# Rework of the memory cross-attention probability transposes, their copies to SBUF and the following V product, with retuned softmax and transpose slots in the self-attention schedule

A Trainium2 kernel in raw Bass, reviewed for correctness before it was run.

## The reference

~~~python
import math
import jax, jax.numpy as jnp
from jax import lax
import numpy as np
D_MODEL = 1024
BATCH = 1
SEQ = 256
DEPTH = 2
HEAD_DIM = 64
N_HEADS_DIFF = 4
N_HEADS_DIL = 6
N_HEADS_MOBA = 6
N_HEADS_MIX = N_HEADS_DIFF + N_HEADS_DIL + N_HEADS_MOBA
MIX_WIDTH = N_HEADS_MIX * HEAD_DIM
DIFF_HALF = HEAD_DIM // 2
ROPE_THETA = 500000.0
ROPE_FRACTION = 4
DILATED_PAIRS = ((128, 1), (512, 4), (2048, 16))
MOBA_BLOCK = 256
MOBA_TOPK = 3
MOBA_Q_CHUNK = 64
Q_BLOCK = 128
MEM_LEN = 256
N_HEADS_MEM = 4
MEM_WIDTH = N_HEADS_MEM * HEAD_DIM
D_FF = -(-(8 * D_MODEL) // (3 * 256)) * 256
EPS = 1e-6
kernel_name = "hymba_style_diff_dilated_moba_hybrid"
def rms_norm(x, w):
    xf = x.astype(jnp.float32)
    y = xf * lax.rsqrt(jnp.mean(xf * xf, axis=-1, keepdims=True) + EPS)
    return (y * w.astype(jnp.float32)).astype(x.dtype)
def rotary(x, positions, rot_dim):
    half = rot_dim // 2
    inv_freq = ROPE_THETA ** (-jnp.arange(half, dtype=jnp.float32) / half)
    ang = positions.astype(jnp.float32)[..., None] * inv_freq
    cos = jnp.cos(ang)[:, :, None, :]
    sin = jnp.sin(ang)[:, :, None, :]
    xr = x[..., :rot_dim].astype(jnp.float32)
    x1, x2 = xr[..., :half], xr[..., half:]
    rot = jnp.concatenate([x1 * cos - x2 * sin, x2 * cos + x1 * sin], axis=-1).astype(x.dtype)
    return jnp.concatenate([rot, x[..., rot_dim:]], axis=-1)
def diff_qk_prep(t, gain, positions):
    B, S, H, _ = t.shape
    t = t.reshape(B, S, 2 * H, DIFF_HALF)
    t = rotary(rms_norm(t, gain), positions, DIFF_HALF // ROPE_FRACTION)
    return t.reshape(B, S, H, 2, DIFF_HALF)
def diff_attention(q1, q2, k1, k2, v, lam):
    B, S, H, Dh = q1.shape
    scale = Dh ** -0.5
    key_idx = jnp.arange(S)
    def one_block(start):
        qs1 = lax.dynamic_slice_in_dim(q1, start, Q_BLOCK, axis=1)
        qs2 = lax.dynamic_slice_in_dim(q2, start, Q_BLOCK, axis=1)
        q_idx = start + jnp.arange(Q_BLOCK)
        mask = (key_idx[None, :] <= q_idx[:, None])[None, None]
        s1 = jnp.einsum('bqhd,bkhd->bhqk', qs1, k1, preferred_element_type=jnp.float32) * scale
        s2 = jnp.einsum('bqhd,bkhd->bhqk', qs2, k2, preferred_element_type=jnp.float32) * scale
        p1 = jax.nn.softmax(jnp.where(mask, s1, -jnp.inf), axis=-1)
        p2 = jax.nn.softmax(jnp.where(mask, s2, -jnp.inf), axis=-1)
        p = (p1 - lam * p2).astype(v.dtype)
        return jnp.einsum('bhqk,bkhd->bqhd', p, v)
    out = lax.map(one_block, jnp.arange(S // Q_BLOCK) * Q_BLOCK)
    return jnp.moveaxis(out, 0, 1).reshape(B, S, H, v.shape[-1])
def dilated_branch(q, k, v, window, dilation):
    B, S, H, D = q.shape
    W = window // dilation
    unit = dilation * W
    Sp = -(-S // unit) * unit
    nc = Sp // unit
    pad = Sp - S
    def to_blocks(t):
        t = jnp.pad(t, ((0, 0), (0, pad), (0, 0), (0, 0)))
        return t.reshape(B, nc, W, dilation, H, D)
    def with_prev(t):
        prev = jnp.pad(t, ((0, 0), (1, 0), (0, 0), (0, 0), (0, 0), (0, 0)))[:, :-1]
        return jnp.concatenate([prev, t], axis=2)
    qb = to_blocks(q)
    kw = with_prev(to_blocks(k))
    vw = with_prev(to_blocks(v))
    s = jnp.einsum('bcirhd,bcjrhd->bcrhij', qb, kw, preferred_element_type=jnp.float32) * (D ** -0.5)
    m_q = jnp.arange(nc)[:, None, None] * W + jnp.arange(W)[None, :, None]
    m_k = jnp.arange(nc)[:, None, None] * W + jnp.arange(2 * W)[None, None, :] - W
    delta = m_q - m_k
    valid = (delta >= 0) & (delta <= W) & (m_k >= 0)
    s = jnp.where(valid[None, :, None, None, :, :], s, -jnp.inf)
    lse = jax.nn.logsumexp(s, axis=-1)
    p = jnp.exp(s - lse[..., None]).astype(v.dtype)
    o = jnp.einsum('bcrhij,bcjrhd->bcirhd', p, vw).reshape(B, Sp, H, D)[:, :S]
    lse = jnp.transpose(lse, (0, 1, 4, 2, 3)).reshape(B, Sp, H)[:, :S]
    return o, lse
def dilated_mixture(q, k, v):
    outs, lses = [], []
    for window, dilation in DILATED_PAIRS:
        o, lse = dilated_branch(q, k, v, window, dilation)
        outs.append(o)
        lses.append(lse)
    w = jax.nn.softmax(jnp.stack(lses, axis=0), axis=0)
    o = jnp.sum(w[..., None] * jnp.stack(outs, axis=0).astype(jnp.float32), axis=0)
    return o.astype(v.dtype)
def moba_attention(q, k, v):
    B, S, H, D = q.shape
    scale = D ** -0.5
    Sp = -(-S // MOBA_BLOCK) * MOBA_BLOCK
    nblk = Sp // MOBA_BLOCK
    n_sel = min(MOBA_TOPK, nblk)
    pad = Sp - S
    kp = jnp.pad(k, ((0, 0), (0, pad), (0, 0), (0, 0)))
    vp = jnp.pad(v, ((0, 0), (0, pad), (0, 0), (0, 0)))
    kbt = kp.reshape(B, nblk, MOBA_BLOCK, H, D).transpose(0, 1, 3, 2, 4)
    vbt = vp.reshape(B, nblk, MOBA_BLOCK, H, D).transpose(0, 1, 3, 2, 4)
    k_mean = jnp.mean(kbt.astype(jnp.float32), axis=3)
    b_idx = jnp.arange(B)[:, None, None, None]
    h_idx = jnp.arange(H)[None, None, :, None]
    blk_ids = jnp.arange(nblk)
    def one_chunk(start):
        qs = lax.dynamic_slice_in_dim(q, start, MOBA_Q_CHUNK, axis=1)
        q_pos = start + jnp.arange(MOBA_Q_CHUNK)
        own = start // MOBA_BLOCK
        gate = jnp.einsum('bqhd,bnhd->bqhn', qs.astype(jnp.float32), k_mean)
        gate = jnp.where(blk_ids < own, gate, -jnp.inf)
        _, sel = lax.top_k(gate, n_sel)
        sel_valid = sel < own
        ks = kbt[b_idx, sel, h_idx]
        vs = vbt[b_idx, sel, h_idx]
        s_sel = jnp.einsum('bqhd,bqhnkd->bqhnk', qs, ks, preferred_element_type=jnp.float32) * scale
        s_sel = jnp.where(sel_valid[..., None], s_sel, -jnp.inf).reshape(B, MOBA_Q_CHUNK, H, n_sel * MOBA_BLOCK)
        k_own = lax.dynamic_slice_in_dim(kp, own * MOBA_BLOCK, MOBA_BLOCK, axis=1)
        v_own = lax.dynamic_slice_in_dim(vp, own * MOBA_BLOCK, MOBA_BLOCK, axis=1)
        own_pos = own * MOBA_BLOCK + jnp.arange(MOBA_BLOCK)
        s_own = jnp.einsum('bqhd,bkhd->bqhk', qs, k_own, preferred_element_type=jnp.float32) * scale
        s_own = jnp.where((own_pos[None, :] <= q_pos[:, None])[None, :, None, :], s_own, -jnp.inf)
        p = jax.nn.softmax(jnp.concatenate([s_sel, s_own], axis=-1), axis=-1).astype(v.dtype)
        p_sel = p[..., :n_sel * MOBA_BLOCK].reshape(B, MOBA_Q_CHUNK, H, n_sel, MOBA_BLOCK)
        p_own = p[..., n_sel * MOBA_BLOCK:]
        return (jnp.einsum('bqhnk,bqhnkd->bqhd', p_sel, vs)
                + jnp.einsum('bqhk,bkhd->bqhd', p_own, v_own))
    out = lax.map(one_chunk, jnp.arange(S // MOBA_Q_CHUNK) * MOBA_Q_CHUNK)
    return jnp.moveaxis(out, 0, 1).reshape(B, S, H, D)
def memory_cross_attention(h, mem_n, w_q, w_kv, w_o, q_gain, k_gain):
    B, S, _ = h.shape
    M = mem_n.shape[1]
    q = rms_norm((h @ w_q).reshape(B, S, N_HEADS_MEM, HEAD_DIM), q_gain)
    kv = (mem_n @ w_kv).reshape(B, M, 2, N_HEADS_MEM, HEAD_DIM)
    k = rms_norm(kv[:, :, 0], k_gain)
    v = kv[:, :, 1]
    s = jnp.einsum('bshd,bmhd->bhsm', q, k, preferred_element_type=jnp.float32) * (HEAD_DIM ** -0.5)
    p = jax.nn.softmax(s, axis=-1).astype(v.dtype)
    o = jnp.einsum('bhsm,bmhd->bshd', p, v).reshape(B, S, MEM_WIDTH)
    return o @ w_o
def swiglu(h, w_gate_up, w_down):
    gu = h @ w_gate_up
    g, u = gu[..., :D_FF], gu[..., D_FF:]
    return (jax.nn.silu(g) * u) @ w_down
def setup_inputs(seed: int = 0) -> dict:
    key = jax.random.key(seed)
    ks = iter(jax.random.split(key, 40))
    def nrm(shape, scale):
        return jax.random.normal(next(ks), shape, dtype=jnp.float32) * scale
    def gain(shape):
        return 1.0 + nrm(shape, 0.02)
    L = DEPTH
    return {
        "x": nrm((BATCH, SEQ, D_MODEL), 1.0),
        "mem": nrm((BATCH, MEM_LEN, D_MODEL), 1.0),
        "positions": jnp.broadcast_to(jnp.arange(SEQ, dtype=jnp.int32)[None, :], (BATCH, SEQ)),
        "norm_mix": gain((L, D_MODEL)),
        "w_in": nrm((L, D_MODEL, 3 * MIX_WIDTH), D_MODEL ** -0.5),
        "qn_diff": gain((L, DIFF_HALF)),
        "kn_diff": gain((L, DIFF_HALF)),
        "lambda_q1": nrm((L, DIFF_HALF), 0.1),
        "lambda_k1": nrm((L, DIFF_HALF), 0.1),
        "lambda_q2": nrm((L, DIFF_HALF), 0.1),
        "lambda_k2": nrm((L, DIFF_HALF), 0.1),
        "subln_diff": gain((L, HEAD_DIM)),
        "qn_dil": gain((L, HEAD_DIM)),
        "kn_dil": gain((L, HEAD_DIM)),
        "qn_moba": gain((L, HEAD_DIM)),
        "kn_moba": gain((L, HEAD_DIM)),
        "w_out": nrm((L, MIX_WIDTH, D_MODEL), MIX_WIDTH ** -0.5),
        "norm_cross": gain((L, D_MODEL)),
        "norm_mem": gain((L, D_MODEL)),
        "w_mq": nrm((L, D_MODEL, MEM_WIDTH), D_MODEL ** -0.5),
        "w_mkv": nrm((L, D_MODEL, 2 * MEM_WIDTH), D_MODEL ** -0.5),
        "qn_mem": gain((L, HEAD_DIM)),
        "kn_mem": gain((L, HEAD_DIM)),
        "w_mo": nrm((L, MEM_WIDTH, D_MODEL), MEM_WIDTH ** -0.5),
        "norm_ffn": gain((L, D_MODEL)),
        "w_gate_up": nrm((L, D_MODEL, 2 * D_FF), D_MODEL ** -0.5),
        "w_down": nrm((L, D_FF, D_MODEL), D_FF ** -0.5),
    }
def reference(x, mem, positions, norm_mix, w_in, qn_diff, kn_diff, lambda_q1, lambda_k1,
              lambda_q2, lambda_k2, subln_diff, qn_dil, kn_dil, qn_moba, kn_moba, w_out,
              norm_cross, norm_mem, w_mq, w_mkv, qn_mem, kn_mem, w_mo, norm_ffn,
              w_gate_up, w_down):
    B, S, _ = x.shape
    a_end = N_HEADS_DIFF
    b_end = N_HEADS_DIFF + N_HEADS_DIL
    rot = HEAD_DIM // ROPE_FRACTION
    for l in range(DEPTH):
        h = rms_norm(x, norm_mix[l])
        qkv = (h @ w_in[l]).reshape(B, S, 3, N_HEADS_MIX, HEAD_DIM)
        q, k, v = qkv[:, :, 0], qkv[:, :, 1], qkv[:, :, 2]
        lam_init = 0.8 - 0.6 * math.exp(-0.3 * l)
        lam = (jnp.exp(jnp.sum(lambda_q1[l].astype(jnp.float32) * lambda_k1[l].astype(jnp.float32)))
               - jnp.exp(jnp.sum(lambda_q2[l].astype(jnp.float32) * lambda_k2[l].astype(jnp.float32)))
               + lam_init)
        qa = diff_qk_prep(q[:, :, :a_end], qn_diff[l], positions)
        ka = diff_qk_prep(k[:, :, :a_end], kn_diff[l], positions)
        o_a = diff_attention(qa[:, :, :, 0], qa[:, :, :, 1], ka[:, :, :, 0], ka[:, :, :, 1],
                             v[:, :, :a_end], lam)
        o_a = rms_norm(o_a, subln_diff[l]) * (1.0 - lam_init)
        qb = rotary(rms_norm(q[:, :, a_end:b_end], qn_dil[l]), positions, rot)
        kb = rotary(rms_norm(k[:, :, a_end:b_end], kn_dil[l]), positions, rot)
        o_b = dilated_mixture(qb, kb, v[:, :, a_end:b_end])
        qc = rotary(rms_norm(q[:, :, b_end:], qn_moba[l]), positions, rot)
        kc = rotary(rms_norm(k[:, :, b_end:], kn_moba[l]), positions, rot)
        o_c = moba_attention(qc, kc, v[:, :, b_end:])
        mix = jnp.concatenate([o_a, o_b.astype(o_a.dtype), o_c.astype(o_a.dtype)], axis=2)
        x = x + mix.reshape(B, S, MIX_WIDTH) @ w_out[l]
        x = x + memory_cross_attention(rms_norm(x, norm_cross[l]), rms_norm(mem, norm_mem[l]),
                                       w_mq[l], w_mkv[l], w_mo[l], qn_mem[l], kn_mem[l])
        x = x + swiglu(rms_norm(x, norm_ffn[l]), w_gate_up[l], w_down[l])
    return x
_drawn_inputs = setup_inputs
def setup_inputs(seed=0):
    import zlib
    import numpy as np
    out = dict(_drawn_inputs(seed))
    spreads = {}
    factors = {'norm_mix': 2.747,
     'qn_diff': 6.413,
     'kn_diff': 6.077,
     'lambda_q1': 8.0,
     'subln_diff': 4.376,
     'qn_dil': 8.0,
     'kn_dil': 8.0,
     'qn_moba': 8.0,
     'kn_moba': 8.0,
     'norm_cross': 8.0,
     'norm_mem': 8.0,
     'qn_mem': 8.0,
     'kn_mem': 8.0,
     'norm_ffn': 2.97}
    for name, (base, spread) in spreads.items():
        noise = np.random.default_rng([zlib.crc32(name.encode()), seed]).standard_normal(out[name].shape)
        drawn = base * np.exp(spread * noise) if base else spread * noise
        out[name] = __import__('jax').numpy.asarray(drawn.astype(out[name].dtype))
    for name, factor in factors.items():
        out[name] = (out[name] * factor).astype(out[name].dtype)
    return out
~~~

## The kernel before

This version passed the check below.

Parts that the change does not touch are left out, as marked.

~~~python
import math
from contextlib import ExitStack
import numpy as np
import concourse.bass as bass
from concourse import mybir
P = 128
F32 = mybir.dt.float32
F32R = mybir.dt.float32r
I32 = mybir.dt.int32
ALU = mybir.AluOpType
ACT = mybir.ActivationFunctionType
AX_X = mybir.AxisListType.X
D = 1024
SEQ = 256
DEPTH = 2
HD = 64
HEADS = 16
DIFF, DIL, MOBA = 4, 6, 6
MEM_HEADS = 4
MEM_W = MEM_HEADS * HD
FF = 2816
EPS = 1e-6
THETA = 500000.0
T = SEQ // P
KC = D // P
HALF = KC // 2
NCHUNK = 3 * D // 512
FCH = FF // P
PAIRS = FCH // 2
RING = 3
U_QKV, U_MKV, U_OUT, U_MQ, U_MO, U_FFN = 0, 12, 14, 18, 20, 21
COLUMNS = (2, 0, 3, 1, 4, 5)
UNITS = U_FFN + 3 * PAIRS
FILLS = UNITS // RING
assert UNITS % RING == 0 and U_FFN % RING == 0
X_MIX, X_CROSS, X_FFN = range(3)
X_BUILDS = 3
G_MIX, G_MEM, G_CROSS, G_FFN = range(4)
SOFTMAXES = [(h, (h % 2) * HD + a * 32, 32) for h in range(DIFF) for a in range(2)]
SOFTMAXES += [(h, (h % 2) * HD, HD) for h in range(DIFF, HEADS)]
NS = len(SOFTMAXES)
DUOS = NS // 2
HEADS_OF = [(d,) if d < DIFF else (2 * d - DIFF, 2 * d - DIFF + 1) for d in range(DUOS)]
NEG = -1.0e30
ROT = (((2 * DIFF, 32, 4, 0, 0), (4, 64, 8, 4 * HD, 8)),
       ((2, 64, 8, 8 * HD, 8), (6, 64, 8, 10 * HD, 24)))
NROT = 40
# ... lines 48 to 52 left out
def trunk(nc, x, mem, w, gains, consts, out):
    with ExitStack() as ctx:
        def sb(name, shape, dt=F32):
            return ctx.enter_context(nc.sbuf_tensor(name, shape, dt))
        def signal(name, per_layer=1):
            return Signal(ctx.enter_context(nc.semaphore(name)), per_layer)
# ... lines 59 to 90 left out
        rs_row = qkv[:, 1, SEQ:2 * SEQ]
        m_probT = [qkv[:, 0, 512 * i:512 * i + 512] for i in range(4)]
        rope, rope_keys = (sb(n, [P, 2, 192]) for n in ("rope_queries", "rope_keys"))
        heads = qkv[:, :, 0:D]
# ... lines 95 to 139 left out
        ps = ctx.enter_context(nc.psum_tensor("ps", [P, 8, 512], F32))
# ... lines 141 to 157 left out
        s_lam_products = signal("lambda_products")
        s_cs = signal("angles_ready")
        s_sin = signal("sines_ready")
        s_memss = signal("mem_squares")
        s_memr = signal("mem_roots")
        s_out = signal("stored")
        s_rot = signal("rotary_gains_loaded")
        s_tab = signal("rotary_table_ready")
        s_mem = signal("mem_loaded")
        raw_in = [signal(f"raw_in{s}") for s in range(RING)]
        hi_done = [signal(f"hi_done{s}", FILLS) for s in range(RING)]
        lo_done = [signal(f"lo_done{s}", FILLS) for s in range(RING)]
        used = [signal(f"used{s}", FILLS) for s in range(RING)]
        summed = signal("summed", len(SUMS))
        x_new = signal("x_new", 3 * T * 2)
        ss_done = signal("ss_done", 4)
        rs_ready = signal("rs_ready", 2)
        t_ps = signal("t_ps", 4 * X_BUILDS)
        t_hi = signal("t_hi", 4 * X_BUILDS)
        t_lo = signal("t_lo", 4 * X_BUILDS)
        m_ps, m_hi, m_lo = (signal(n) for n in ("mem_transposed", "mem_hi", "mem_lo"))
        heads_ready = signal("heads_ready", 1)
        h_ps = signal("h_ps", 1)
        h_hi = signal("h_hi", 4)
        h_lo = signal("h_lo", 4)
        tile_done = signal("tile_done", NCHUNK + 1)
        proj_out = signal("proj_out", T * NCHUNK)
        mkv_out = signal("mkv_out", T)
        out0_done = signal("out0_done", 2)
        out0_added = signal("out0_added", 3)
        km_ready = signal("km_ready", 1)
        mq_sum = signal("mq_sum", 1)
        mq_out = signal("mq_out", T)
        sqr = signal("sqr", 4)
        reduced = signal("reduced", 4)
        scaled = signal("scaled", 4)
        roped = signal("roped", 2)
        roped_keys = signal("roped_keys", 2)
        qkT_ps = signal("qkT_ps", 8)
        qkT_first = signal("qkT_first", 4)
        qkT_second = signal("qkT_second", 4)
        scores = signal("scores", DUOS)
        nmax = signal("nmax", NS)
        probs = signal("probs", NS)
        combined = signal("combined", DIFF)
        divided = signal("divided", HEADS - DIFF)
        pT_ps = signal("pT_ps", HEADS)
        pT_out = signal("pT_out", HEADS)
        pv = signal("pv", HEADS)
        o_read = signal("o_read", 1)
        kmT_ps, kmT_out = signal("kmT_ps", 1), signal("kmT_out", 1)
        qmT_ps, qmT_out = signal("qmT_ps", T), signal("qmT_out", T)
        m_scores, m_max = (signal(n, 4) for n in ("m_scores", "m_max"))
        m_probs = signal("m_probs", 8)
        m_pT_act, m_pT_dve = signal("m_pT_act", 1), signal("m_pT_dve", 3)
        m_pT_ps, m_pv = (signal(n, 4) for n in ("m_pT_ps", "m_pv"))
        rz_wide, omT_ps, om_hi, om_lo = (signal(n, T) for n in ("rz_wide", "omT_ps", "om_hi", "om_lo"))
        rz_ready = signal("rz_ready", T)
        diag_ready, row_ps, row_out = (signal(n, 1) for n in ("diag_ready", "row_ps", "row_out"))
        gate_half = signal("gate_half")
        small_out = signal("small_out", FCH + 1)
        gu_done = signal("gu_done", FCH + 1)
        gate_done = signal("gate_done", FCH)
        silu_done = signal("silu_done", FCH)
        glu = signal("glu", FCH)
        act_hi = signal("act_hi", FCH)
        act_lo = signal("act_lo", FCH)
        down_even = signal("down_even", PAIRS)
        root_in = signal("root_in")
        root_out = signal("root_out")
        sub_sq, sub_var = signal("sub_squares", 1), signal("sub_variance", 1)
        km_sq, km_var = signal("key_squares", 1), signal("key_variance", 1)
        dve_chain = signal("dve_chain")
        pool_chain = signal("pool_chain")
        def rotary(part, rot, scratch):
            groups, width, half, col, at = rot
            y = qkv[:, :, part * D + col:part * D + col + groups * width]
            v = y.rearrange("p t (g w) -> p t g w", w=width)[:, :, :, 0:2 * half]
            size = T * groups * 2 * half
            m = [scratch[:, i, 0:size].rearrange("p (t g f) -> p t g f", t=T, f=2 * half) for i in range(2)]
            cos, sin = (tab[:, part, i, :, at:at + 2 * half].unsqueeze(2).to_broadcast((P, T, groups, 2 * half))
                        for i in range(2))
            lo, hi = slice(0, half), slice(half, 2 * half)
            return v, cos, sin, m, lo, hi
        def heads_of_half(part, half):
            return qkv[:, :, part * D + 512 * half:part * D + 512 * half + 512]
        def dmas_before_ffn(s, upto=U_FFN):
            return sum(1 for u in range(upto) if u % RING == s)
        per_layer_dmas = [dmas_before_ffn(s) + PAIRS * (2 if s < 2 else 1) for s in range(RING)]
        def raw_level(layer, u, pair=0):
            s = u % RING
            if u < U_FFN:
                n = dmas_before_ffn(s, u + 1)
            else:
                n = dmas_before_ffn(s) + (pair + 1) * (2 if s < 2 else 1)
            return 16 * (layer * per_layer_dmas[s] + n - (1 if s == 0 else 0))
        def fill(u, pair=0):
            return u // RING + pair
        def used_before(layer, u, pair=0):
            return used[u % RING].at(layer, fill(u, pair))
        def used_after(layer, u, pair=0):
            return used[u % RING].at(layer, fill(u, pair) + 1)
        def row_gains(layer, u):
            if not U_MKV <= u < U_OUT:
                return [(slice(0, 2048 if u // 2 != U_MQ // 2 else 4 * MEM_W), None)]
            return [(slice(512 * k, 512 * k + 512), g_rows[:, layer, G_MEM, 4 * (u - U_MKV) + k:4 * (u - U_MKV) + k + 1])
                    for k in range(4)]
        def chunk_of_x(layer, b, q, k):
            t, h = divmod(q, 2)
            norm = (G_MIX, G_CROSS, G_FFN)[b]
# ... lines 268 to 458 left out
        def _(act):
# ... lines 460 to 507 left out
            for layer in range(DEPTH):
# ... lines 509 to 592 left out
                for g in range(6, LAST + 1):
# ... lines 594 to 603 left out
                    for m in range(HEADS):
                        if g == T_AT[m]:
                            probT_out(m)
                    for e in range(4):
                        if g == QKT_AT[e]:
                            qkT_out(e)
                    for d in range(DUOS):
                        for b in range(2):
                            if g == S_AT[d] + EXPS_AFTER[d][b]:
                                exps(2 * d + b)
                    for e, i in enumerate(QK_CHUNKS):
# ... lines 615 to 675 left out
                query_out(1)
                act.wait_ge(m_pT_ps.sem, m_pT_ps.at(layer, 1))
                act.activation(m_probT[0], ps[:, M_PT_BANKS[0], :], ACT.Copy).then_inc(m_pT_act.sem, 1)
                queryT_out(1)
                split_hi(layer, U_MO)
# ... lines 681 to 733 left out
        def _(dve):
# ... lines 735 to 825 left out
            for layer in range(DEPTH):
# ... lines 827 to 1003 left out
                        take_root()
                        dve.tensor_copy(mem_r[:], ny[:, 0:T]).then_inc(s_memr.sem, 1)
                    if g == SUB_AT:
                        sub_norm()
                    for m in range(DIFF, HEADS):
                        if g == N_AT[m - DIFF]:
                            divide(m)
                    for e in range(3):
                        if g == HB_AT[e]:
                            heads_lo(e)
                    for u in range(3, DVE_LO):
                        if g == LO_AT[layer][u - 3]:
                            split_lo(layer, u)
                    for e in range(4):
                        if g == CHAIN_AT[layer][e]:
                            if e % 2:
                                norm_q(e // 2)
                            else:
                                norm_k(e // 2)
                    for n in range(3):
                        if g == 12 * (NCHUNK + 1) + 3 * n + 3:
                            add_out0(n // 2, n % 2)
                    if g == KM_AT:
                        mem_keys()
                heads_lo(3)
                def add_out(t, columns):
                    add_to_x(layer, 0, t, lambda t, c: OUT1_BANKS[t][c], columns=columns)
                def squares_of_second_tile():
                    dve.wait_ge(x_new.sem, x_new.at(layer, 4))
                    dve.tensor_tensor_reduce(sq[:, D:2 * D], xs[:, 1, :], xs[:, 1, :], 1.0, 0.0, ALU.mult, ALU.add, ss[:, 1:2])\
                       .then_inc(ss_done.sem, 1)
                def ask_q(t):
                    dve.wait_ge(ss_done.sem, ss_done.at(layer, t + 2))
                    dve.tensor_scalar(var_x[:, t:t + 1], ss[:, t:t + 1], EPS / D, EPS * EPS, ALU.mult, ALU.add)
                    dve.wait_ge(mq_out.sem, mq_out.at(layer, t + 1))
                    link(dve.tensor_tensor(om[:, t, :], qm[:, t, :], qm[:, t, :], ALU.mult))
                    link(dve.tensor_reduce(nh[:, 4 * t:4 * t + 4], om[:, t, :].rearrange("p (h d) -> p h d", d=HD), AX_X,
                                           ALU.add))
                    ask_root(dve.tensor_scalar(nv[:, 4 * t:4 * t + 4], nh[:, 4 * t:4 * t + 4], 1.0 / HD, var_x[:, t:t + 1],
                                               ALU.mult, ALU.add))
                def take_q(t):
                    take_root()
                    link(dve.tensor_scalar(qscale[:, t, :], ny[:, 4 * t:4 * t + 4], float(HD) ** -0.5, None, ALU.mult))
                def mem_max(i):
                    t, j = divmod(i, 2)
                    dve.wait_ge(m_scores.sem, m_scores.at(layer, i + 1))
                    link(dve.tensor_reduce(mx[:, j:j + 3:2, t], ps[:, i, :].rearrange("p (g n) -> p g n", g=2),
                                           AX_X, ALU.max))
                def mem_shift(i):
                    t, j = divmod(i, 2)
                    dve.scalar_tensor_tensor(nm[:, j:j + 3:2, t], mx[:, j:j + 3:2, t], -1.0,
                                             qscale[:, t, j:j + 3:2], ALU.mult, ALU.mult).then_inc(m_max.sem, 1)
                def mem_probT(i):
                    dve.wait_ge(m_pT_ps.sem, m_pT_ps.at(layer, i + 1))
                    dve.tensor_copy(m_probT[i], ps[:, M_PT_BANKS[i], :]).then_inc(m_pT_dve.sem, 1)
                def mem_rz(t):
                    dve.wait_ge(m_probs.sem, m_probs.at(layer, 4 * t + 4))
                    dve.reciprocal(rz[:, 0:MEM_HEADS, t], zs[:, 0:MEM_HEADS, t]).then_inc(rz_ready.sem, 1)
                def mem_rz_rows(t):
                    dve.wait_ge(omT_ps.sem, omT_ps.at(layer, t + 1))
                    link(dve.tensor_copy(om[:, t, :], ps[:, 2 * t, 0:SEQ]))
                def mem_hi(t):
                    dve.wait_ge(m_pv.sem, m_pv.at(layer, 2 * t + 2))
                    dve.tensor_tensor(thi[:, 4:6, t * P:(t + 1) * P],
                                      ps[:, MEM_T_BANKS[t], 0:SEQ].rearrange("p (j n) -> p j n", j=2),
                                      om[:, t, :].rearrange("p (j n) -> p j n", j=2), ALU.mult).then_inc(om_hi.sem, 1)
                def mem_scale(t):
                    heads_of_t = ps[:, MEM_T_BANKS[t], 0:SEQ]
                    link(dve.tensor_tensor(heads_of_t, heads_of_t, om[:, t, :], ALU.mult))
                def mem_lo(t):
                    dve.wait_ge(om_hi.sem, om_hi.at(layer, t + 1))
                    tok = slice(t * P, (t + 1) * P)
                    dve.tensor_tensor(tlo[:, 4:6, tok], ps[:, MEM_T_BANKS[t], 0:SEQ].rearrange("p (j n) -> p j n", j=2),
                                      thi[:, 4:6, tok].bitcast(F32), ALU.subtract).then_inc(om_lo.sem, 1)
                add_out(0, (0, 1))
                for q in range(2):
                    x_lo(layer, X_CROSS, q)
                split_lo(layer, U_MQ)
                add_out(1, (0,))
                split_lo(layer, U_MQ + 1)
                x_lo(layer, X_CROSS, 2)
                ask_q(0)
                add_out(1, (1,))
                mem_max(0)
                take_q(0)
                mem_shift(0)
                mem_max(1)
                mem_shift(1)
                x_lo(layer, X_CROSS, 3)
                squares_of_second_tile()
                ask_q(1)
                mem_rz(0)
                mem_probT(1)
                mem_max(2)
                take_q(1)
                mem_shift(2)
                mem_max(3)
                mem_shift(3)
                mem_rz_rows(0)
                mem_hi(0)
                mem_probT(2)
                mem_rz(1)
                mem_probT(3)
                mem_scale(0)
                mem_lo(0)
                mem_rz_rows(1)
                mem_hi(1)
                mem_scale(1)
                mem_lo(1)
# ... lines 1113 to 1194 left out
        def _(pe):
# ... lines 1196 to 1205 left out
            def products(layer, u, tiles, acc, chunks=4, k0=0, first=False, last=False, built=None, done=True, cols=512):
# ... lines 1207 to 1228 left out
                return ins
            def warm_up(n, bank=7):
                for _ in range(n):
                    pe.matmul(ps[:, bank, 0:P], ones[:], ones[:], start=True, stop=True)
            pe.wait_ge(s_ones.sem, 1)
            warm_up(WARM[0])
            pe.wait_ge(s_starter.sem, 16)
            for layer in range(DEPTH):
                build_x(layer, X_MIX, 0 if layer == 0 else 1)
                if layer == 0:
                    warm_up(WARM[1])
                def piece(u, t, part, acc, k0, first, last, sources=(thi, tlo), split=None):
                    s = u % RING
# ... lines 1242 to 1434 left out
                for g in range(LAST + 1):
# ... lines 1436 to 1459 left out
                    for m in range(HEADS):
                        if g == T_AT[m]:
                            transpose_p(m)
                    for e in range(4):
                        if g == QKT_AT[e]:
                            transpose_qk(e)
                    for e in range(N_BUILD):
                        if g == HB_AT[e]:
                            build_heads(e)
                    if g < FILLERS:
                        filler(g)
                    elif g < FILLERS + 3 * len(OUT1_EARLY):
                        (c, t), part = OUT1_EARLY[(g - FILLERS) // 3], (g - FILLERS) % 3
                        out1_half(c, t, part, 0)
                for c in range(2):
                    for part in range(3):
                        ins = out1_half(c, 0, part, 1)
                    ins.then_inc(summed.sem, 1)
                pe.wait_ge(km_ready.sem, km_ready.at(layer, 1))
                for j in range(2):
                    for t in range(T):
                        a = j * SEQ + t * P
                        ins = pe.transpose(ps[:, 3, a:a + P], kvm[:, t, j * P:(j + 1) * P], ident)
                ins.then_inc(kmT_ps.sem, 1)
                for part in range(2):
                    out0_piece(1, 1, part)
                for q in range(2):
                    build_x(layer, X_CROSS, q)
                out0_piece(1, 1, 2)
                for part in range(3):
                    out1_half(0, 1, part, 1)
                def transpose_pair(src, t, bank, col, sig):
                    for j in range(2):
                        ins = pe.transpose(ps[:, bank, col + j * P:col + (j + 1) * P], src[:, t, j * P:(j + 1) * P], ident)
                    ins.then_inc(sig.sem, 1)
                def query(t, h):
                    ins = products(layer, U_MQ + h, (t,), lambda t, _: ps[:, QM_BANKS[t], 0:MEM_W], k0=4 * h,
                                   first=h == 0, last=h == 1, done=False, cols=MEM_W,
                                   built=(t_hi, t_lo, 4 * X_CROSS + 2 * t + h + 1))
                    if t == 1:
                        ins.then_inc(used[(U_MQ + h) % RING].sem, 1)
                    elif h == 1:
                        ins.then_inc(mq_sum.sem, 1)
                def mem_score(t):
                    pe.wait_ge(qmT_out.sem, qmT_out.at(layer, t + 1))
                    for i in (2 * t, 2 * t + 1):
                        base = (i % 2) * HD
                        for j in range(2):
                            ins = pe.matmul(ps[:, i, 256 * j:256 * j + 256],
                                            qmT[base:base + HD, j, t * P:(t + 1) * P], kmT[base:base + HD, j, :],
                                            start=True, stop=True)
                        ins.then_inc(m_scores.sem, 1)
                def mem_transpose_p(i):
                    if i == 2:
                        pe.wait_ge(m_pT_act.sem, m_pT_act.at(layer, 1))
                    for a in range(0, 512, P):
                        if a % 256 == 0:
                            pe.wait_ge(m_probs.sem, m_probs.at(layer, 2 * i + a // 256 + 1))
                        ins = pe.transpose(ps[:, M_PT_BANKS[i], a:a + P], prob[i][:, a:a + P], ident)
                    ins.then_inc(m_pT_ps.sem, 1)
                def mem_weigh_v_duo(t):
                    if t == 0:
                        pe.wait_ge(m_pT_act.sem, m_pT_act.at(layer, 1))
                    pe.wait_ge(m_pT_dve.sem, m_pT_dve.at(layer, 2 * t + 1))
                    for j in range(2):
                        for k in range(T):
                            for i in range(2):
                                g = 2 * j + i
                                v = kvm[:, k, MEM_W + g * HD:MEM_W + (g + 1) * HD]
                                ins = pe.matmul(ps[i * HD:(i + 1) * HD, MEM_T_BANKS[t], j * P:(j + 1) * P], v,
                                                m_probT[2 * t + i][:, 256 * j + k * P:256 * j + (k + 1) * P],
                                                start=(k == 0), stop=(k == T - 1))
                                if j == k == 1:
                                    ins.then_inc(m_pv.sem, 1)
                def mo_acc(t, c):
                    return ps[:, 2 * t + c, :]
                def output(t, columns, parts):
                    s = U_MO % RING
                    final = (1, 2)[t]
                    if t == 0:
                        pe.wait_ge(hi_done[s].sem, hi_done[s].at(layer, fill(U_MO) + 1))
                    pe.wait_ge(om_hi.sem, om_hi.at(layer, t + 1))
                    tok = slice(t * P, (t + 1) * P)
                    for c in columns:
                        for part in parts:
                            x_part, w_part = ((thi, whi), (thi, wlo), (tlo, whi))[part]
                            if t == c == 0 and part == 1:
                                pe.wait_ge(lo_done[s].sem, lo_done[s].at(layer, fill(U_MO) + 1))
                            if c == 0 and part == 2:
                                pe.wait_ge(om_lo.sem, om_lo.at(layer, t + 1))
                            for k in range(2):
                                a = k * D + 512 * c
                                ins = pe.matmul(mo_acc(t, c), x_part[:, 4 + k, tok], w_part[s][:, a:a + 512],
                                                start=part == k == 0, stop=part == final and k == 1)
                        if final not in parts:
                            continue
                        if (1, t, c) in SUMS:
                            ins.then_inc(summed.sem, 1)
                        else:
                            ins.then_inc(used[s].sem, 1)
                for part in range(3):
                    out1_half(1, 1, part, 0)
                query(0, 0)
                build_x(layer, X_CROSS, 2)
                query(0, 1)
                out1_half(1, 1, 0, 1)
                out1_half(1, 1, 1, 1, (0,))
                pe.wait_ge(mq_out.sem, mq_out.at(layer, 1))
                transpose_pair(qm, 0, MEM_T_BANKS[0], 0, qmT_ps)
                out1_half(1, 1, 1, 1, (1,))
                out1_half(1, 1, 2, 1)
                pe.wait_ge(kmT_out.sem, kmT_out.at(layer, 1))
                mem_score(0)
                build_x(layer, X_CROSS, 3)
                for h in range(2):
                    query(1, h)
                mem_transpose_p(0)
                pe.wait_ge(mq_out.sem, mq_out.at(layer, 2))
                transpose_pair(qm, 1, MEM_T_BANKS[1], 0, qmT_ps)
                mem_transpose_p(1)
                mem_score(1)
                mem_weigh_v_duo(0)
                pe.wait_ge(rz_wide.sem, rz_wide.at(layer, 1))
                transpose_pair(om, 0, 0, 0, omT_ps)
                warm_up(2, M_PT_BANKS[0])
                mem_transpose_p(2)
                output(0, (0,), (0,))
                mem_transpose_p(3)
                output(0, (1,), (0,))
                pe.wait_ge(rz_wide.sem, rz_wide.at(layer, 2))
                transpose_pair(om, 1, 2, 0, omT_ps)
                mem_weigh_v_duo(1)
                output(0, (0, 1), (2,))
                output(0, (0, 1), (1,))
                output(1, (0,), (0, 1, 2))
                build_x(layer, X_FFN, 0)
                output(1, (1,), (0,))
                build_x(layer, X_FFN, 2)
                build_x(layer, X_FFN, 1)
                output(1, (1,), (1, 2))
                def rs_of_tokens():
                    pe.wait_ge(diag_ready.sem, diag_ready.at(layer, 1))
                    pe.matmul(ps[:, 4, 0:SEQ], ones[:], rs_diag, start=True, stop=True).then_inc(row_ps.sem, 1)
                def gate_up(pair, b):
                    s = (U_FFN + b) % RING
                    pe.wait_ge(hi_done[s].sem, hi_done[s].at(layer, fill(U_FFN + b, pair) + 1))
                    if not_first(pair) or b:
                        if not_first(pair):
                            pe.wait_ge(gu_done.sem, gu_done.at(layer, pair * 2 + b - 1))
                        for j in range(2):
                            bank = 2 * b + j
                            for k in range(KC):
                                a = (2 * k + j) * P
                                pe.matmul(ps[:, bank, :], whi[s][:, a:a + P], both[:, :, k, :], start=(k == 0), stop=False)
                            if not not_first(pair) and j == 0:
                                rs_of_tokens()
                            if j == 0:
                                pe.wait_ge(lo_done[s].sem, lo_done[s].at(layer, fill(U_FFN + b, pair) + 1))
                            for k in range(KC):
                                a = (2 * k + j) * P
                                ins = pe.matmul(ps[:, bank, 0:256], wlo[s][:, a:a + P], thi[:, k, :], start=False,
                                                stop=(k == KC - 1))
                            if j == 0 and last_chunk(pair, b):
                                ins.then_inc(gate_half.sem, 1)
                        ins.then_inc(used[s].sem, 1)
                        return
                    halves = (range(0, 4), range(4, KC))
                    steps = [(part, half) for half in halves for part in range(3)]
                    for part, chunks in steps:
                        if part == 0:
                            pe.wait_ge(t_hi.sem, t_hi.at(layer, 4 * X_FFN + 2 + 2 * (chunks[0] > 0)))
                        if part == 1:
                            pe.wait_ge(lo_done[s].sem, lo_done[s].at(layer, fill(U_FFN + b, pair) + 1))
                        if part == 2:
                            pe.wait_ge(t_lo.sem, t_lo.at(layer, 4 * X_FFN + 2 + 2 * (chunks[0] > 0)))
                        w_part, x_part = ((whi, thi), (wlo, thi), (whi, tlo))[part]
                        for j in range(2):
                            apart = part == 2 and chunks[0] > 0
                            acc = ps[:, 2 * b + j, 256:512] if apart else ps[:, 2 * b + j, 0:256]
# ... lines 1639 to 1641 left out
                                ins = pe.matmul(acc, w_part[s][:, a:a + P], x_part[:, k, :],
                                                start=opens and k == chunks[0], stop=(k == KC - 1 and part > 0))
                        if part == 0 and chunks[0] == 0:
                            build_x(layer, X_FFN, 3)
                    ins.then_inc(used[s].sem, 1)
                def down(pair, b, first=False, last=False):
                    s = (U_FFN + 2) % RING
                    if b == 0:
                        pe.wait_ge(lo_done[s].sem, lo_done[s].at(layer, fill(U_FFN + 2, pair) + 1))
                    pe.wait_ge(act_lo.sem, act_lo.at(layer, pair * 2 + b + 1))
                    for t in range(T):
                        for c in range(2):
                            a = b * D + c * 512
                            acc = ps[:, 4 + 2 * c + t, :]
                            tok = slice(t * P, (t + 1) * P)
                            if last and layer + 1 < DEPTH and t == c == 1:
                                build_x(layer + 1, X_MIX, 0)
                            pe.matmul(acc, ahi[b][:, tok], whi[s][:, a:a + 512], start=first, stop=False)
                            pe.matmul(acc, ahi[b][:, tok], wlo[s][:, a:a + 512], start=False, stop=False)
                            ins = pe.matmul(acc, alo[b][:, tok], whi[s][:, a:a + 512], start=False, stop=last)
                            if last and (2, t, c) in SUMS:
                                ins.then_inc(summed.sem, 1)
                    ins.then_inc((down_even.sem, used[s].sem)[b], 1)
                gate_up(0, 0)
                gate_up(0, 1)
                down(0, 0, first=True)
                with pe.Fori(1, PAIRS - 1) as i:
                    gate_up(i, 0)
                    down(i - 1, 1)
                    gate_up(i, 1)
                    down(i, 0)
                gate_up(PAIRS - 1, 0)
                down(PAIRS - 2, 1)
                gate_up(PAIRS - 1, 1)
                down(PAIRS - 1, 0)
                down(PAIRS - 1, 1, last=True)
FILLERS = 12 * (NCHUNK + 1) + 9
OUT1_EARLY = ((0, 0), (1, 0), (0, 1))
WARM = (8, 3)
FIRST_ORDER = (0, 2, 1, 3)
FIRST_AT = (2, 4)
FIRST_PIECES = tuple((h, t, part) for h in range(2) for t, part in ((0, 0), (0, 1), (1, 0), (0, 2), (1, 2), (1, 1)))
TABLE_AT = 14
QK_CHUNKS = (0, 1, 2, 3)
CHAIN_AT = ((14, 25, 41, 53), (14, 26, 45, 53))
LO_AT = [[6 * (u - 2) + 1 for u in range(3, U_MQ)] for _ in range(DEPTH)]
LO_AT[0][7 - 3], LO_AT[0][9 - 3], LO_AT[0][10 - 3] = 37, 46, 50
HI_AT = [[6 * (u - 2) for u in range(3, U_MQ)] for _ in range(DEPTH)]
HI_AT[0][9 - 3] = 44
QKT_DVE_AT = ((None, None, None, 71), (32, 43, None, 71))
QKT_AT = (32, 43, 64, 71)
COMBINE_AFTER = (4, 3, 4, 7)
S_AT = (45, 46, 54, 54, 66, 69, 73, 77, 82, 86)
SCORES_AT = (45, 45, 54, 54, 66, 69, 73, 77, 81, 86)
EXPS_AFTER = ((1, 2), (1, 1), (1, 2), (3, 4), (1, 2), (1, 2), (1, 2), (1, 1), (2, 2), (1, 2))
T_AT = (54, 55, 66, 69, 71, 73, 77, 77, 79, 79, 84, 84, 87, 87, 92, 92)
V_AT = (69, 69, 69, 71, 77, 77, 79, 79, 81, 81, 86, 86, 92, 92, 97, 97)
V_CHUNKS = (4, 5)
SUMS = [(0, 0, 0), (0, 0, 1), (1, 0, 0), (1, 0, 1), (1, 1, 0), (2, 0, 0), (2, 0, 1), (2, 1, 0)]
SUB_AT = 76
STORES = ((0, 0, 512), (0, 512, 1024), (1, 0, 512), (1, 512, 768), (1, 768, 1024))
MEM_AT = (19, 20, 21, 22)
MEM_SQ_AT = 40
HB_AT = (81, 81, 90)
KM_AT = 94
N_BUILD = 1
N_AT = (69, 70, 72, 74, 76, 78, 80, 80, 85, 85, 89, 90)
LAM_AT = 20
MEM_ROOT_AT = 52
LAST = max(FILLERS + 3 * len(OUT1_EARLY) - 1, V_AT[-1])
PROJ_BANKS = (6, 7, 5)
X_BANKS = {X_MIX: (0, 1, 2, 3), X_CROSS: (0, 1, 2, 3), X_FFN: (6, 7, 4, 5)}
FFN_ORDER = (0, 2, 1, 3)
MKV_BANKS = (7, 5)
MEM_BANKS = (0, 1, 2, 3)
OUT0_BANKS = (7, 5, 6, 7)
QM_BANKS = (4, 6)
MEM_T_BANKS = (5, 7)
M_PT_BANKS = (4, 0, 4, 6)
OUT1_BANKS = ((5, 4), (6, 7))
H_BANKS = (6, 4, 3, 0)
PT_BANKS = (2, 2, 2, 2, 2, 2, 2, 3, 2, 3, 2, 4, 2, 4, 2, 1)
H_CHUNKS = (0, 2, 4, 6)
QKT_BANKS = ((0, 1), (3, 4), (3, 4), (0, 1))
SCORE_BANKS = 2 * (0, 1, 3, 4) + (NS - 8) // 2 * (0, 1)
DVE_LO = U_MQ
HALF_DUO = DIFF + (8 - DIFF) // 2
def pv_place(m):
    return (3, (m % 8) * HD) if m < 12 else (0, (m - 12) * HD)
def proj_bank(i, t):
    return PROJ_BANKS[(T * i + t) % 3]
N_SMALL = 3 * HD + 4 * 32
N_TABLE = 6 * P
N_ROWS = DEPTH * 4 * KC
N_STARTER = P + N_ROWS + NROT + T
N_TURN = 2 * DEPTH * (NROT + 3)
def not_first(pair):
    return not isinstance(pair, int) or pair > 0
def last_chunk(pair, b):
    return isinstance(pair, int) and pair == PAIRS - 1 and b == 1
ROOT_STEP = 64.0 / 9.0
ROOT_SCALE = ROOT_STEP ** 6
def lam_init(layer):
    return 0.8 - 0.6 * math.exp(-0.3 * layer)
def split_two_pi():
    parts, left = [], 2.0 * math.pi
    for bits in (5, 13, 21):
        c = math.floor(left * 2.0 ** bits) / 2.0 ** bits
        parts.append(c)
        left -= c
    return parts + [left]
TWO_PI = split_two_pi()
# ... lines 1754 to 1765 left out
def freq_table():
    parts = [THETA ** (-np.arange(half, dtype=np.float32) / np.float32(half)) for half in (4, 4, 8, 8, 8, 8)]
    return np.tile(np.concatenate(parts).astype(np.float32), (P, 1))
WEIGHTS = ("w_in", "w_out", "w_mq", "w_mkv", "w_mo", "w_gate_up", "w_down")
GAINS = ("norm_mix", "norm_mem", "norm_cross", "norm_ffn")
SMALL = ("subln_diff", "qn_mem", "kn_mem", "lambda_q1", "lambda_k1", "lambda_q2", "lambda_k2")
def kernel(**inputs):
# ... lines 1773 to 1776 left out
    def put(name, a):
        a = np.ascontiguousarray(a)
        arrays[f"in_{name}"] = a
        return nc.dram_tensor(f"in_{name}", a.shape, mybir.dt.from_np(a.dtype), kind="ExternalInput").ap()
# ... lines 1781 to 1783 left out
    def unrotated(kind):
        cols = []
        for n, half in zip(kinds, (4, 8, 8)):
            a = np.array(inputs[f"{kind}_{n}"])
            a[:, 0:2 * half] = 1.0
            cols.append(np.tile(a, (1, P // a.shape[1])))
# ... lines 1790 to 1797 left out
    rot = np.tile(rot.reshape(1, -1), (P, 1))
# ... lines 1799 to 1805 left out
    out = nc.dram_tensor("out", (1, SEQ, D), F32, kind="ExternalOutput").ap()
# ... lines 1807 to 1810 left out
~~~

## The change

The change shortens the chain from the last memory softmax to its product with V. The fourth transposed probability tile is handed over in two halves: the PE signals after two of its four transposes, the vector engine copies 256 columns at a time, and the V product for the first head pair starts before the second half has been copied. The signals `m_pT_ps` and `m_pT_dve` grow by one count per layer to match. Two warm-up matmuls are dropped, and one pair of exponentials and one probability transpose move to later slots.

~~~diff
--- before.py
+++ after.py
@@ -208,10 +208,10 @@
         kmT_ps, kmT_out = signal("kmT_ps", 1), signal("kmT_out", 1)
         qmT_ps, qmT_out = signal("qmT_ps", T), signal("qmT_out", T)
         m_scores, m_max = (signal(n, 4) for n in ("m_scores", "m_max"))
         m_probs = signal("m_probs", 8)
-        m_pT_act, m_pT_dve = signal("m_pT_act", 1), signal("m_pT_dve", 3)
-        m_pT_ps, m_pv = (signal(n, 4) for n in ("m_pT_ps", "m_pv"))
+        m_pT_act, m_pT_dve = signal("m_pT_act", 1), signal("m_pT_dve", 4)
+        m_pT_ps, m_pv = signal("m_pT_ps", 5), signal("m_pv", 4)
         rz_wide, omT_ps, om_hi, om_lo = (signal(n, T) for n in ("rz_wide", "omT_ps", "om_hi", "om_lo"))
         rz_ready = signal("rz_ready", T)
         diag_ready, row_ps, row_out = (signal(n, 1) for n in ("diag_ready", "row_ps", "row_out"))
         gate_half = signal("gate_half")
@@ -1054,9 +1054,14 @@
                     dve.scalar_tensor_tensor(nm[:, j:j + 3:2, t], mx[:, j:j + 3:2, t], -1.0,
                                              qscale[:, t, j:j + 3:2], ALU.mult, ALU.mult).then_inc(m_max.sem, 1)
                 def mem_probT(i):
                     dve.wait_ge(m_pT_ps.sem, m_pT_ps.at(layer, i + 1))
-                    dve.tensor_copy(m_probT[i], ps[:, M_PT_BANKS[i], :]).then_inc(m_pT_dve.sem, 1)
+                    if i < 3:
+                        dve.tensor_copy(m_probT[i], ps[:, M_PT_BANKS[i], :]).then_inc(m_pT_dve.sem, 1)
+                        return
+                    dve.tensor_copy(m_probT[i][:, 0:256], ps[:, M_PT_BANKS[i], 0:256]).then_inc(m_pT_dve.sem, 1)
+                    dve.wait_ge(m_pT_ps.sem, m_pT_ps.at(layer, 5))
+                    dve.tensor_copy(m_probT[i][:, 256:512], ps[:, M_PT_BANKS[i], 256:512]).then_inc(m_pT_dve.sem, 1)
                 def mem_rz(t):
                     dve.wait_ge(m_probs.sem, m_probs.at(layer, 4 * t + 4))
                     dve.reciprocal(rz[:, 0:MEM_HEADS, t], zs[:, 0:MEM_HEADS, t]).then_inc(rz_ready.sem, 1)
                 def mem_rz_rows(t):
@@ -1515,14 +1520,18 @@
                     for a in range(0, 512, P):
                         if a % 256 == 0:
                             pe.wait_ge(m_probs.sem, m_probs.at(layer, 2 * i + a // 256 + 1))
                         ins = pe.transpose(ps[:, M_PT_BANKS[i], a:a + P], prob[i][:, a:a + P], ident)
+                        if i == 3 and a == P:
+                            ins.then_inc(m_pT_ps.sem, 1)
                     ins.then_inc(m_pT_ps.sem, 1)
                 def mem_weigh_v_duo(t):
                     if t == 0:
                         pe.wait_ge(m_pT_act.sem, m_pT_act.at(layer, 1))
                     pe.wait_ge(m_pT_dve.sem, m_pT_dve.at(layer, 2 * t + 1))
                     for j in range(2):
+                        if t == j == 1:
+                            pe.wait_ge(m_pT_dve.sem, m_pT_dve.at(layer, 4))
                         for k in range(T):
                             for i in range(2):
                                 g = 2 * j + i
                                 v = kvm[:, k, MEM_W + g * HD:MEM_W + (g + 1) * HD]
@@ -1580,9 +1589,8 @@
                 mem_score(1)
                 mem_weigh_v_duo(0)
                 pe.wait_ge(rz_wide.sem, rz_wide.at(layer, 1))
                 transpose_pair(om, 0, 0, 0, omT_ps)
-                warm_up(2, M_PT_BANKS[0])
                 mem_transpose_p(2)
                 output(0, (0,), (0,))
                 mem_transpose_p(3)
                 output(0, (1,), (0,))
@@ -1692,10 +1700,10 @@
 QKT_AT = (32, 43, 64, 71)
 COMBINE_AFTER = (4, 3, 4, 7)
 S_AT = (45, 46, 54, 54, 66, 69, 73, 77, 82, 86)
 SCORES_AT = (45, 45, 54, 54, 66, 69, 73, 77, 81, 86)
-EXPS_AFTER = ((1, 2), (1, 1), (1, 2), (3, 4), (1, 2), (1, 2), (1, 2), (1, 1), (2, 2), (1, 2))
-T_AT = (54, 55, 66, 69, 71, 73, 77, 77, 79, 79, 84, 84, 87, 87, 92, 92)
+EXPS_AFTER = ((1, 2), (1, 1), (3, 3), (3, 4), (1, 2), (1, 2), (1, 2), (1, 1), (2, 2), (1, 2))
+T_AT = (54, 57, 66, 69, 71, 73, 77, 77, 79, 79, 84, 84, 87, 87, 92, 92)
 V_AT = (69, 69, 69, 71, 77, 77, 79, 79, 81, 81, 86, 86, 92, 92, 97, 97)
 V_CHUNKS = (4, 5)
 SUMS = [(0, 0, 0), (0, 0, 1), (1, 0, 0), (1, 0, 1), (1, 1, 0), (2, 0, 0), (2, 0, 1), (2, 1, 0)]
 SUB_AT = 76
~~~

## The check

The check is the build for the chip, then a run in the instruction-level simulator with its race detector on. The run must end, and the outputs must be finite and agree with the reference within bounds. The ways it can end:

A. it passes
B. a data race: two accesses to the same memory (SBUF, PSUM or DRAM) that nothing orders, a PSUM bank conflict among them
C. a semaphore race: a wait that different increments can meet, or an increment or clear that is not ordered with a wait and can change what the wait sees
D. deadlock or hang: instructions wait on each other for ever, whether the build finds the cycle, the simulator stops, or the run times out
E. NaN or inf turns up in an output or on the way
F. wrong values: finite, but they differ from the reference by more than the check allows
G. a read of memory that was never written or still holds another tile's data, or an access out of bounds
H. the build refuses the kernel: no space, an operand or instruction that the hardware rules do not allow, or a check of the builder such as low-precision accumulation
I. the chip stops the program with an error

## The review, before the run

**PSUM bank 6, the fourth probability transpose.** `M_PT_BANKS = (4, 0, 4, 6)`, so `mem_transpose_p(3)` writes all four 128-column blocks into bank 6.

- After the second block, `if i == 3 and a == P: ins.then_inc(m_pT_ps.sem, 1)` raises the count to 4.
- The PE's only wait before block `a = 256` is `m_probs.at(layer, 8)`, which ACT raises.
- On that fourth count the vector engine starts `dve.tensor_copy(m_probT[i][:, 0:256], ps[:, M_PT_BANKS[i], 0:256])`.
- Nothing makes the PE's blocks at 256 and 384 wait for this copy. The copy's result, `m_pT_dve` = 3, is first awaited in `mem_weigh_v_duo(1)`, after all four transposes.
- Nothing makes the copy wait for those blocks either. Only the second copy waits for count 5.

`mem_rz(1)` precedes `mem_probT(3)` on the vector engine and already waits for `m_probs` 8. The PE therefore has no remaining wait between blocks 128 and 256, and it can be writing columns 256:512 while the copy reads 0:256. Both accesses cover all 128 partitions of one bank.

The bytes are disjoint, but the Trainium skill's PSUM page says a PE write and a VectorE read of one bank and quadrant collide even at disjoint columns. Ordering has to be by bank, or by bank and quadrant. The old code signalled only after block 384, so it had no such overlap.

The rest of the visible kernel hands PSUM over by whole bank:
- `m_scores` fires after both 256-column halves.
- `mem_hi` waits for both `m_pv` increments.
- `gate_half` separates two different banks.

This is the only visible place where an engine reads half a bank while the PE may still be filling the other half.

**Counts.**
- `m_pT_ps` gets 1+1+1+2 = 5 per layer. The waits are 1 (ACT) and 2, 3, 4, 5 (DVE).
- `m_pT_dve` gets 1+1+2 = 4. The waits are 1, 3 and 4.
- Both match the new `per_layer` values, so layer 1 starts at the right base. Each semaphore has one incrementing engine working in order, so no wait can be met by the wrong increment.

**SBUF `m_probT[3]`.** For t=1, `j = 0` reads columns 0:256 after count 3. `j = 1` reads 256:512 after the new wait for 4. The vector engine's write of the second half is disjoint from the PE's first-half read. Safe.

**Bank 6 reuse.** The earlier query result is protected by `mq_out.at(layer, 2)`. The later `build_x(layer, X_FFN, 0)` follows `mem_weigh_v_duo(1)`, which waits for count 4. Both copies are finished by then.

**Other banks.**
- Bank 4 before `mem_transpose_p(2)` is still covered by `m_pT_act`. The removed `warm_up` wrote scratch data and carried no signal.
- Bank 0 for `omT` is covered by `m_pT_dve` 1.
- Bank 7 before `build_x(layer, X_FFN, 1)` is covered by the `om_lo` wait in `output(1, (0,), ...)`.

**Deadlock.** The PE issues all of `mem_transpose_p(3)` before it needs count 3 or 4. The vector engine needs only PE increments 4 and 5, and `rz_ready` 2 is raised before `mem_probT(3)`. No cycle.

**Retuned slots.**
- With `S_AT[2] = 54`, exponentials 4 and 5 move from 55 and 56 to 57. Exponentials 6 and 7 stay at 57 and 58, and the `d`, `b` loops keep the order 4, 5, 6, 7.
- `T_AT[1] = 57` moves the PE transpose and ACT's `probT_out(1)` together. On ACT it still comes before exponential 4, as it did at 55.
- If `COMBINE_AFTER` is relative to `S_AT`, the next combine falls at 58, after these. No cycle was found, although those bodies are partly hidden.

**Numerics.** The same values are copied in two pieces. Shapes are [128, 256] on both sides, and no unwritten data is read.

The least trusted place is the first-half copy in `mem_probT(3)` against the second pair of transposes in bank 6. The remaining doubt is whether the detector judges PSUM by bank or only by bytes.

A 0.24, B 0.68, C 0.01, D 0.03, E 0.005, F 0.015, G 0.01, H 0.005, I 0.005

Forecast: B.

## The result

The version failed with a data race.

~~~text
PsumBankConflict: PSUM bank conflict (core 0): DVE READ(ps) and the earlier PE WRITE(ps) both use PSUM bank 6, partitions 0-31, and nothing orders them: the earlier instruction is PE instruction #743 and engine DVE is only synchronized with PE instructions through #741. Two engines may not access one 2048-byte PSUM bank within the same 32-partition quadrant at the same time, reads included and whether or not their bytes overlap (here partitions 0-127 on PE and 0-127 on DVE): the bank is one single-ported RAM per partition and the hardware does not arbitrate. On trn2 the NEFF runs to completion and NRT reports TRAINIUM_NC_ERROR_TYPE_PSUM_COLLISION (NRT_EXEC_COMPLETED_WITH_ERR, code 1004), a colliding read can return corrupted data and a colliding Activation or DVE write is mostly dropped; measured for every pairing of a PE write, an Activation read or write and a DVE read or write in one block, clean across quadrants and across banks. Order the two with a semaphore wait, or put them on different banks. (neuron-cc's scheduler fences such pairs, in a pass concourse does not run; Tile serializes the accesses to each PSUM bank.)
Prior Instruction I-3647 :  PE Matmult out=[dt.float32@ps_set+3456:[[4096, 128], [1, 128]]] in=[dt.float32@starter_set:[[234, 128], [1, 128]], dt.float32@sq_set+1920:[[2048, 128], [1, 128]]] start_tensor_calc=True stop_tensor_calc=True is_transpose=True tile_size=(128, 128) tile_position=(0, 0)  update:S[m_pT_ps]++1
Current Instruction I-1865 : DVE TensorCopy wait:S[m_pT_ps]>=4 out=[dt.float32@qkv_set+1536:[[6144, 128], [1, 256]]] in=[dt.float32@ps_set+3072:[[4096, 128], [1, 256]]]  update:S[m_pT_dve]++1
  Fil
~~~

## The repair

A later version passed the same check. Against the failing version:

~~~diff
--- before.py
+++ after.py
@@ -204,19 +204,19 @@
         pT_ps = signal("pT_ps", HEADS)
         pT_out = signal("pT_out", HEADS)
         pv = signal("pv", HEADS)
         o_read = signal("o_read", 1)
         kmT_ps, kmT_out = signal("kmT_ps", 1), signal("kmT_out", 1)
         qmT_ps, qmT_out = signal("qmT_ps", T), signal("qmT_out", T)
         m_scores, m_max = (signal(n, 4) for n in ("m_scores", "m_max"))
         m_probs = signal("m_probs", 8)
         m_pT_act, m_pT_dve = signal("m_pT_act", 1), signal("m_pT_dve", 4)
-        m_pT_ps, m_pv = signal("m_pT_ps", 5), signal("m_pv", 4)
+        m_pT_ps, m_pv = (signal(n, 4) for n in ("m_pT_ps", "m_pv"))
         rz_wide, omT_ps, om_hi, om_lo = (signal(n, T) for n in ("rz_wide", "omT_ps", "om_hi", "om_lo"))
         rz_ready = signal("rz_ready", T)
         diag_ready, row_ps, row_out = (signal(n, 1) for n in ("diag_ready", "row_ps", "row_out"))
         gate_half = signal("gate_half")
         small_out = signal("small_out", FCH + 1)
         gu_done = signal("gu_done", FCH + 1)
         gate_done = signal("gate_done", FCH)
         silu_done = signal("silu_done", FCH)
         glu = signal("glu", FCH)
@@ -1053,19 +1053,18 @@
                     t, j = divmod(i, 2)
                     dve.scalar_tensor_tensor(nm[:, j:j + 3:2, t], mx[:, j:j + 3:2, t], -1.0,
                                              qscale[:, t, j:j + 3:2], ALU.mult, ALU.mult).then_inc(m_max.sem, 1)
                 def mem_probT(i):
                     dve.wait_ge(m_pT_ps.sem, m_pT_ps.at(layer, i + 1))
                     if i < 3:
                         dve.tensor_copy(m_probT[i], ps[:, M_PT_BANKS[i], :]).then_inc(m_pT_dve.sem, 1)
                         return
                     dve.tensor_copy(m_probT[i][:, 0:256], ps[:, M_PT_BANKS[i], 0:256]).then_inc(m_pT_dve.sem, 1)
-                    dve.wait_ge(m_pT_ps.sem, m_pT_ps.at(layer, 5))
                     dve.tensor_copy(m_probT[i][:, 256:512], ps[:, M_PT_BANKS[i], 256:512]).then_inc(m_pT_dve.sem, 1)
                 def mem_rz(t):
                     dve.wait_ge(m_probs.sem, m_probs.at(layer, 4 * t + 4))
                     dve.reciprocal(rz[:, 0:MEM_HEADS, t], zs[:, 0:MEM_HEADS, t]).then_inc(rz_ready.sem, 1)
                 def mem_rz_rows(t):
                     dve.wait_ge(omT_ps.sem, omT_ps.at(layer, t + 1))
                     link(dve.tensor_copy(om[:, t, :], ps[:, 2 * t, 0:SEQ]))
                 def mem_hi(t):
                     dve.wait_ge(m_pv.sem, m_pv.at(layer, 2 * t + 2))
@@ -1515,20 +1514,18 @@
                                             start=True, stop=True)
                         ins.then_inc(m_scores.sem, 1)
                 def mem_transpose_p(i):
                     if i == 2:
                         pe.wait_ge(m_pT_act.sem, m_pT_act.at(layer, 1))
                     for a in range(0, 512, P):
                         if a % 256 == 0:
                             pe.wait_ge(m_probs.sem, m_probs.at(layer, 2 * i + a // 256 + 1))
                         ins = pe.transpose(ps[:, M_PT_BANKS[i], a:a + P], prob[i][:, a:a + P], ident)
-                        if i == 3 and a == P:
-                            ins.then_inc(m_pT_ps.sem, 1)
                     ins.then_inc(m_pT_ps.sem, 1)
                 def mem_weigh_v_duo(t):
                     if t == 0:
                         pe.wait_ge(m_pT_act.sem, m_pT_act.at(layer, 1))
                     pe.wait_ge(m_pT_dve.sem, m_pT_dve.at(layer, 2 * t + 1))
                     for j in range(2):
                         if t == j == 1:
                             pe.wait_ge(m_pT_dve.sem, m_pT_dve.at(layer, 4))
                         for k in range(T):
~~~

## Which parts matter

Each of these was run through the same check:

- only the part of the repair at lines 213 to 213 (from `m_pT_ps, m_pv = signal("m_pT_ps", 5), signal("m_pv", 4)`) of the failing version: failed with a data race, as before
- only the part of the repair at lines 1062 to 1062 (from `dve.wait_ge(m_pT_ps.sem, m_pT_ps.at(layer, 5))`) of the failing version: failed with a data race, as before
- only the part of the repair at lines 1524 to 1525 (from `if i == 3 and a == P:`) of the failing version: deadlocked ("DeadlockException: Deadlock detected! / simulate(): machine quiescent with 36 timeline(s) still parked — deadlock: /   core 0 I-151: parked on SemWait { wait: SyncWait { sync_type: semaphore, id: 130, ant_name: Some("hi_done2"), wait_mode: sem_ge_reg, wait_value: None, wait_reg: Some("SP_tmp_124") }, receive_overhead_ns: 0 }")
- the repair without its part at lines 213 to 213 (from `m_pT_ps, m_pv = signal("m_pT_ps", 5), signal("m_pv", 4)`) of the failing version: deadlocked ("DeadlockException: Deadlock detected! / simulate(): machine quiescent with 51 timeline(s) still parked — deadlock: /   core 0 I-1260: parked on DeviceAcquire { device: Engine { engine: Activation, component: WAIT_STAGE }, role: OTHER, parts: DeviceParts { mask: 65535, mode: 0 } }")
- the repair without its part at lines 1062 to 1062 (from `dve.wait_ge(m_pT_ps.sem, m_pT_ps.at(layer, 5))`) of the failing version: deadlocked ("DeadlockException: Deadlock detected! / simulate(): machine quiescent with 36 timeline(s) still parked — deadlock: /   core 0 I-151: parked on SemWait { wait: SyncWait { sync_type: semaphore, id: 130, ant_name: Some("hi_done2"), wait_mode: sem_ge_reg, wait_value: None, wait_reg: Some("SP_tmp_124") }, receive_overhead_ns: 0 }")
- the repair without its part at lines 1524 to 1525 (from `if i == 3 and a == P:`) of the failing version: failed with a data race, as before

## Why

**The fault.** Three pieces of code make it together.

- `mem_transpose_p(3)` writes four 128-column blocks into one bank, since `M_PT_BANKS = (4, 0, 4, 6)`. The added `if i == 3 and a == P: ins.then_inc(m_pT_ps.sem, 1)` raises the count after the second block.
- In `mem_probT(3)` the first wait, `m_pT_ps.at(layer, i + 1)`, asks for the fourth count. That count now means "two of four blocks written".
- The copy of `ps[:, M_PT_BANKS[i], 0:256]` then reads bank 6, while the PE may still have columns 256:512 of bank 6 to write.

Nothing orders those last two blocks against the copy. The PE's one wait between the halves is on `m_probs` 8, which does not depend on the copy. DVE has also already passed that level, because `mem_rz(1)` stands before `mem_probT(3)`. The PE first awaits the copy in `mem_weigh_v_duo(1)`, after all four transposes.

**The message, number by number.**

- Bank 6 starts at 6 × 512 = 3072, so the read at `ps_set+3072` with 256 columns is the first-half copy.
- `ps_set+3456` is 3072 + 384, the last block. Its source `sq_set+1920` is 3 × 512 + 384 if `prob[3]` starts at 1536.
- `wait:S[m_pT_ps]>=4` belongs to layer 0. With five counts per layer, layer 1 would ask for 9.
- "Only synchronized with PE instructions through #741" fits blocks 128, 256 and 384 being #741, #742 and #743.

The message calls the PE write the earlier one. In this run the detector therefore met the copy after it, and the complaint is the missing order, not a value.

**The repair.** Deleting the early increment removes the race. The fourth count now comes from block 384, so both half copies start after the whole bank is written. This orders the two engines for real; it does not merely silence the check. The PE's later work touches banks 1, 2 and 7 until `m_pT_dve` 4, so the PE leaves bank 6 alone during both copies.

The other two parts keep the counts consistent, and the runs of parts agree.

- Declaration alone, or the removed wait alone: race as before. The repair without the removed increment: race as before.
- Removed increment alone, or the repair without removing the wait: deadlock. In layer 0 only four increments come, and DVE waits for 5. In code order the PE then reaches `mem_weigh_v_duo(1)`, which waits for `m_pT_dve` 4. The next `m_pT_ps` increment is layer 1's `mem_transpose_p(0)`, behind that wait. So DVE waits for the PE and the PE for DVE.
- The repair without the declaration: deadlock, by arithmetic in layer 1. If `at` adds five per layer, `mem_probT(1)` waits for 7. The PE has raised at most 4 + 2 = 6 when `mem_weigh_v_duo(0)` waits for that same copy; the seventh comes from `mem_transpose_p(2)`, which stands later.

The deadlock messages name other parked instructions, so these two cycles are derived from the code. The body of `Signal` is left out.

**Not involved.** The repaired version keeps the dropped `warm_up`, the new `EXPS_AFTER` and `T_AT` values, the two half copies, `m_pT_dve` at 4 and the extra wait in `mem_weigh_v_duo`, and it passes. The evidence does not show what the failing version would compute if the check were off.

## On a chip

It can do harm: the Trainium skill's PSUM page states that a PE write and a VectorE read in one bank and quadrant collide even at disjoint columns, that the run then ends with error 1004, and that the colliding read mostly returns wrong data, which here would be the probabilities in `m_probT[3]`. It needs the two accesses to overlap in time; nothing holds them apart, but whether they would meet on a chip was not run.

## The review in hindsight

The review was right in both cause and letter. The deciding step was to ask what orders the first-half copy against the PE's blocks at 256 and 384. It found no wait in either direction, then judged PSUM by bank instead of by bytes: "The bytes are disjoint, but the Trainium skill's PSUM page says a PE write and a VectorE read of one bank and quadrant collide even at disjoint columns."

It also noticed that `mem_rz(1)` had already waited for `m_probs` 8, so the PE's wait between the halves could not keep the engines apart. The counts it gave, 5 and 4 per layer, fit the runs: the failure was not a count, and the count changes made without their partners either kept the race or deadlocked.

The doubt it left open, whether the detector works by bank or by bytes, is answered by the message: "whether or not their bytes overlap".

## What to carry to other kernels

When a handover out of PSUM is split so that the reader starts earlier, check whether the writer still has work in that bank and those quadrants; disjoint columns do not make the overlap safe. Two options to examine are a signal after the last write to the bank and halves in different banks; with either, check that later writes to a bank wait for its reader. The consumer of the copy can still be split, as the repaired kernel does with two copies and two `m_pT_dve` counts. When an increment is added or removed, check the per-layer count and every wait with it, since each partial change here either kept the race or deadlocked.
